# A change to a kernel

A Trainium2 kernel in Tile. Each change is traced through the code before it is run; then its result is given, and at the end why.

## The inputs

From the reference program:

~~~python
D_MODEL = 1024
BATCH = 1
SEQ = 128
DEPTH = 2
DEC_BATCH = 1
DEC_SEQ = 512
PAST_LEN = 128
GRID_W = 64
HEAD_DIM = 64
D_SSM = D_MODEL // 2
SSM_GROUP_CH = 16
SSM_GROUPS = D_SSM // SSM_GROUP_CH
SSM_STATE = 64
N_HEADS_WIN = D_MODEL // (2 * HEAD_DIM)
N_KV_WIN = N_HEADS_WIN // 4
GRP_WIN = N_HEADS_WIN // N_KV_WIN
N_HEADS_GLB = D_MODEL // (2 * HEAD_DIM)
N_KV_GLB = N_HEADS_GLB // 4
GRP_GLB = N_HEADS_GLB // N_KV_GLB
D_WIN = N_HEADS_WIN * HEAD_DIM
D_KV_WIN = N_KV_WIN * HEAD_DIM
D_GLB = N_HEADS_GLB * HEAD_DIM
D_KV_GLB = N_KV_GLB * HEAD_DIM
WINDOW = 128
WIN_BLK = 128
N_SUB = 1 + 2 * WINDOW // WIN_BLK
Q_BLK = 128
ROPE_BASE = 10000.0
D_FF = 4 * D_MODEL
LN_EPS = 1e-5
RMS_EPS = 1e-6
ATTN_SCALE = HEAD_DIM ** -0.5
DEEPNORM_ALPHA = (2.0 * DEPTH) ** 0.25
DEEPNORM_BETA = (8.0 * DEPTH) ** -0.25
NEG_INF = -1e30
IN_SIZES = (D_SSM, D_WIN, D_KV_WIN, D_KV_WIN, D_GLB, D_KV_GLB, D_KV_GLB, D_MODEL, D_MODEL, D_MODEL)
N_IN = sum(IN_SIZES)
~~~

The reference program's inputs, by name, type and shape:

~~~text
x_prompt: float32 [1, 128, 1024]
x_sample: float32 [1, 512, 1024]
state_ssm: float32 [1, 2, 2, 2, 32, 64]
cache_k_win: float32 [1, 2, 128, 2, 64]
cache_v_win: float32 [1, 2, 128, 2, 64]
cache_k_glb: float32 [1, 2, 128, 2, 64]
cache_v_glb: float32 [1, 2, 128, 2, 64]
c: float32 [1, 1024]
c_ctx: float32 [1024]
w_mod: float32 [2, 1024, 6144]
b_mod: float32 [2, 6144]
w_in: float32 [2, 1024, 5120]
ssm_lam_re: float32 [2, 2, 32, 64]
ssm_lam_im: float32 [2, 2, 32, 64]
ssm_log_step: float32 [2, 2, 32]
ssm_b_re: float32 [2, 2, 32, 64, 16]
ssm_b_im: float32 [2, 2, 32, 64, 16]
ssm_c_re: float32 [2, 2, 32, 16, 64]
ssm_c_im: float32 [2, 2, 32, 16, 64]
ssm_d: float32 [2, 512]
w_glu: float32 [2, 512, 512]
sink_win: float32 [2, 8]
q_norm_glb: float32 [2, 64]
k_norm_glb: float32 [2, 64]
w_br_ssm: float32 [2, 512, 1024]
w_br_win: float32 [2, 512, 1024]
w_br_glb: float32 [2, 512, 1024]
w_out: float32 [2, 1024, 1024]
ln1_g: float32 [2, 1024]
ln1_b: float32 [2, 1024]
w_up: float32 [2, 1024, 4096]
w_down: float32 [2, 4096, 1024]
ln2_g: float32 [2, 1024]
ln2_b: float32 [2, 1024]
~~~

## The kernel

This version passes the check below. Parts that the changes do not touch are left out, as marked.

~~~python
import concourse.bass as bass
import concourse.tile as tile
from concourse import mybir
F32 = mybir.dt.float32
F32R = mybir.dt.float32r
BF = mybir.dt.bfloat16
I32 = mybir.dt.int32
AF = mybir.ActivationFunctionType
ALU = mybir.AluOpType
AX = mybir.AxisListType
PSUM = bass.MemoryType.PSUM
DRAM = bass.MemoryType.DRAM
DEPTH = 2
NT = 5
D = 1024
NCH = 84
ALPHA = (2.0 * DEPTH) ** 0.25
LN_EPS = 1e-5
RMS_EPS = 1e-6
SCALE = 64 ** -0.5
WBUFS = 4
AHEAD = ((0, 1, 4, 2, 4, 1), (1, 0, 1, 2, 4, 1))
UA = 3
PREP = (0, 8, 0, 8)
AFF = 0
SPLITS = ((0, 3), (3, 5))
def net(tc, I, O, depth=DEPTH, dbg=None):
    nc = tc.nc
    V, S, G, T, SY = nc.vector, nc.scalar, nc.gpsimd, nc.tensor, nc.sync
    dbg = dbg or {}
    def ap(t, off, dims):
        return bass.AP(tensor=t.tensor, offset=t.offset + off, ap=[list(d) for d in dims])
    def bc(t, off, n):
        return ap(t, off, [[0, 128], [1, n]])
    def dump(name, t):
        if name in dbg:
            SY.dma_start(dbg[name], t)
    base = tc.alloc_tile_pool(name="base", bufs=1, reuse_waits="tile")
    dram = tc.alloc_tile_pool(name="dram", bufs=1, space=DRAM)
    ps = tc.alloc_tile_pool(name="ps", bufs=1, space=PSUM)
    def bank(tag, bufs):
        return ps.tile([128, 512], F32, name="p_" + tag, tag=tag, bufs=bufs)
    mlp = [False]
    turn = [0]
    def pg():
        turn[0] += 1
        return psc() if mlp[0] and turn[0] % 5 in (1, 3, 4) else bank("g", 2)
    def psc():
        return bank("sc", 3)
    def ppt():
        return bank("pt", 2)
    def ppv():
        return bank("pv", 1)
    late = []
    def const(name, shape, later=False):
        t = base.tile(shape, F32, name=name)
        if later:
            late.append((t, name))
        else:
            SY.dma_start(t, I[name])
        return t
    ident = const("ident", [128, 128])
    condT = const("condT", [128, 8, 2])
    bmodT = base.tile([128, 6, 8], F32, name="bmodT")
    lnT = const("lnT", [128, DEPTH, 4, 8], True)
    rope = const("rope", [128, 4, 3, 32], True)
    identb = base.tile([128, 128], BF, name="identb")
    V.tensor_copy(identb, ident)
    maskb = base.tile([128, 384], BF, name="maskb")
    mh = base.tile([128, 8], F32, name="mh")
    V.memset(mh, -0.5)
    scond = base.tile([128, 8, 32], F32, name="scond")
    V.memset(scond, 0.0)
    S.activation(scond[:, :, 0:2], condT, AF.Silu)
    modc = [base.tile([128, 6, 8, 2], F32, name="modc")] * depth
    affA = [base.tile([128, 2, 8, 2], F32, name="affA")] * depth
    affB = [base.tile([128, 2, 8, 2], F32, name="affB")] * depth
    x_d = dram.tile([640, D], F32, name="x_d")
    g_d = [dram.tile([4, D], F32, name=f"g_d{l}") for l in range(depth)]
    u_d = [dram.tile([4, 128, 8, NCH], F32, name=f"u_d{l}") for l in range(depth)]
    y_d = [dram.tile([512, 8, NCH], F32, name=f"y_d{l}") for l in range(depth)]
    q_d = [dram.tile([NT, 128, 512], F32, name=f"q_d{l}") for l in range(depth)]
    s_d = [dram.tile([2, 8, 128, NT * 128], F32, name=f"s_d{l}") for l in range(depth)]
    inop_d = [dram.tile([8, 128, 1024], F32, name=f"inop_d{l}") for l in range(depth)]
    ctab_d = [dram.tile([8, 128, 1024], F32, name=f"ctab_d{l}") for l in range(depth)]
    kk_d = [dram.tile([32, 16, 240], F32, name=f"kk_d{l}") for l in range(depth)]
    mg_d = [dram.tile([128, 32, 128], F32, name=f"mg_d{l}") for l in range(depth)]
    lam8 = [base.tile([128, 2, 2, 32], F32, name="lam8")] * depth
    wp = tc.alloc_tile_pool(name="wp", bufs=1, reuse_waits="tile")
    cnt = {"w": 0, "h": 0}
    def raw_tile(src):
        raw = wp.tile([128, 1024], F32, name="raw", tag="raw", bufs=4)
        SY.dma_start(raw, src)
        return raw
    def split(hi, lo, src, half=False):
        if half:
            S.activation(hi, src, AF.Copy, scale=0.5)
            V.scalar_tensor_tensor(lo, src, 0.5, hi, op0=ALU.mult, op1=ALU.subtract)
        else:
            S.activation(hi, src, AF.Copy)
            V.tensor_tensor(lo, src, hi, op=ALU.subtract)
    def wtile(src, K, slot=None):
        raw = raw_tile(src)
        out = []
        for i in range(2):
            if slot is not None:
                hi, lo = slot(), slot()
            else:
                hi = wp.tile([128, 512], F32R, name="whi", tag="whi", bufs=WBUFS)
                lo = wp.tile([128, 512], F32R, name="wlo", tag="wlo", bufs=WBUFS)
# ... lines 111 to 115 left out
    def cols(ws, a, b):
        return [(x_[:, a:b], y_[:, a:b]) for x_, y_ in ws]
    def tok(a, t0, t1):
        if not isinstance(a, tuple):
            return a[:, t0:t1, :]
        i = 0 if t0 < SPLITS[0][1] else 1
        return a[i][:, t0 - SPLITS[i][0]:t1 - SPLITS[i][0], :]
    def mm_fm(out, ws, acts, t0, t1, ks=None, first=True, last=True):
        n = len(acts)
        for k in ks or range(n):
            ah, al = acts[k]
            wh, wl = ws[k]
            T.matmul(out, wh, tok(ah, t0, t1), start=(first and k == 0), stop=False)
            T.matmul(out, wh, tok(al, t0, t1), start=False, stop=False)
            T.matmul(out, wl, tok(ah, t0, t1), start=False, stop=(last and k == n - 1))
    def mm_tm(out, ws, acts, t, first=True, last=True):
        n = len(acts)
        for k in range(n):
            ah, al = acts[k]
            wh, wl = ws[k]
            ah, al = (tok(z, t, t + 1)[:, 0] for z in (ah, al))
            T.matmul(out, ah, wh, start=(first and k == 0), stop=False)
            T.matmul(out, ah, wl, start=False, stop=False)
            T.matmul(out, al, wh, start=False, stop=(last and k == n - 1))
    def mods_steps(l, rounds, tmp, tmp2=None, acc=False):
        if rounds[0] == 0:
            SY.dma_start(bmodT, I["bmodT"][:, l])
        for r in rounds:
# ... lines 144 to 165 left out
            for q in range(4):
                vec = 2 * r + q // 2
                if vec in (2, 5):
                    P = slice(32 * q, 32 * q + 2)
# ... lines 170 to 175 left out
    def affine(l, w):
        sh, sc = (0, 1) if w == 0 else (3, 4)
        A, B = affA[l][:, w], affB[l][:, w]
        V.tensor_scalar(A, modc[l][:, sc], 1.0, None, op0=ALU.add)
        if w == 0 and l == 0:
            V.tensor_copy(B, modc[l][:, sh])
            return
        g, b = (lnT[:, l - 1, 2], lnT[:, l - 1, 3]) if w == 0 else (lnT[:, l, 0], lnT[:, l, 1])
        V.tensor_tensor(B, A, b.unsqueeze(2).to_broadcast([128, 8, 2]), op=ALU.mult)
        V.tensor_tensor(B, B, modc[l][:, sh], op=ALU.add)
        V.tensor_tensor(A, A, g.unsqueeze(2).to_broadcast([128, 8, 2]), op=ALU.mult)
    def new_h():
        return tuple(tuple(wp.tile([128, 8, t1 - t0, 128], F32R, name=n + str(i), tag=n + str(i), bufs=1)
                           for i, (t0, t1) in enumerate(SPLITS)) for n in ("hh", "hl"))
    def build_h(l, w, h, t, src, tp):
        hh, hl = h
        c = 0 if t == 0 else 1
        for half in range(2):
# ... lines 194 to 197 left out
            hf = tp.tile([128, 4, 128], F32, name="hf", tag="hf", bufs=2)
# ... lines 199 to 205 left out
            i = 0 if t < SPLITS[0][1] else 1
            ks, ti = slice(half * 4, half * 4 + 4), t - SPLITS[i][0]
            split(hh[i][:, ks, ti], hl[i][:, ks, ti], hf)
    def hacts(h):
        return [tuple(tuple(z[:, k] for z in p) for p in h) for k in range(8)]
    def ln_stat(st):
        mv = wp.tile([128, 2], F32, name="mv", tag="mv", bufs=3)
        V.bn_aggr(mv, st)
        ve = wp.tile([128, 3], F32, name="ve", tag="ve", bufs=3)
        V.tensor_scalar(mv[:, 1:2], mv[:, 1:2], LN_EPS, None, op0=ALU.add)
        V.tensor_copy(ve[:, 0:1], mv[:, 0:1])
        G.tensor_tensor(ve[:, 1:2], mv[:, 1:2], mh[:, 0:1], op=ALU.pow)
        return ve
    def ln_tile(z, st):
        ve = ln_stat(st)
        V.scalar_tensor_tensor(ve[:, 2:3], ve[:, 0:1], -1.0, ve[:, 1:2], op0=ALU.mult, op1=ALU.mult)
        S.activation(z, z, AF.Identity, scale=ve[:, 1:2], bias=ve[:, 2:3])
    def s5_prep(l, pp, after=None, use=None):
        pq = ppt
        def t32(name, n=1):
            return pp.tile([128, 32] if n == 1 else [128, n, 32], F32, name=f"{name}_{l}")
        lre, lim, lst = t32("lre"), t32("lim"), t32("lst")
        if after is not None:
            for z in (lre, lim, lst):
                G.tensor_copy(z[:, 0:1], after)
# ... lines 231 to 234 left out
        def tt(o, a, b, op):
            V.tensor_tensor(o, a, b, op=op)
        def ts(o, a, s1, s2, o0, o1=None):
            if o1 is None:
                V.tensor_scalar(o, a, s1, None, op0=o0)
            else:
                V.tensor_scalar(o, a, s1, s2, op0=o0, op1=o1)
        MAGIC = 12582912.0
        def poly(o, r, cs):
            ts(o, r, cs[0], cs[1], ALU.mult, ALU.add)
            for c in cs[2:]:
                tt(o, o, r, ALU.mult)
                ts(o, o, c, None, ALU.add)
        tmp = [t32(f"tmp{i}") for i in range(4)]
        ti = pp.tile([128, 32], I32, name=f"ti_{l}")
        def expm1(o, x, plus1=False):
            k, r, p2, q = tmp
            ts(k, x, 1.4426950408889634, MAGIC, ALU.mult, ALU.add)
# ... lines 253 to 269 left out
        step, xr, th, E, cm1, sn = (t32(n) for n in ("step", "xr", "th", "E", "cm1", "sn"))
        expm1(step, lst, plus1=True)
        tt(xr, lre, step, ALU.mult)
        tt(th, lim, step, ALU.mult)
# ... lines 274 to 293 left out
        Pw = pp.tile([128, 2, 9, 32], F32, name=f"Pw_{l}")
# ... lines 295 to 304 left out
        big = [pp.tile([128, 4, 32], F32, name=f"big{i}_{l}") for i in range(2)]
# ... lines 306 to 333 left out
        ec = pp.tile([128, 2, 8, 32], F32, name=f"ec_{l}")
        ei = pp.tile([128, 2, 8, 32], F32, name=f"ei_{l}")
# ... lines 336 to 339 left out
        dP = pp.tile([128, 8], F32, name=f"dP_{l}")
        SY.dma_start(dP, I["ssm_d"][:, l])
        delta = pp.tile([128, 16], F32, name=f"delta_{l}")
        SY.dma_start(delta, I["delta"])
        KK = pp.tile([128, 8, 144], F32, name=f"KK_{l}")
        yield
        for b in range(8):
            gs = slice(4 * b, 4 * b + 4)
            def pt(name, shape, bufs=1):
                return pp.tile(shape, F32, name=name, tag=f"{name}_{l}", bufs=bufs)
# ... lines 350 to 361 left out
            def vw(t, r_):
                return t[:, r_].unsqueeze(2).to_broadcast([128, 4, 8, 16])
            def ew(t, r_):
                return t[:, r_, :, gs].rearrange("p t g -> p g t").unsqueeze(3).to_broadcast([128, 4, 8, 16])
            def row():
                r = pp.tile([128, D], F32, name="prow", tag="row", bufs=3 if l else 6)
                return r.rearrange("p (r q t o) -> p r q t o", r=2, q=4, t=8)
# ... lines 369 to 375 left out
            PE_ = V if l else G
# ... lines 377 to 396 left out
            for r_ in range(2):
# ... lines 398 to 403 left out
                S.activation(io[:, r_], p.rearrange("p (a b) -> p a b", a=4), AF.Copy)
            if use is not None:
                use[0](b, io)
            else:
# ... lines 408 to 414 left out
    def phase_a(l, h):
        if l == 0:
            pp0 = tc.alloc_tile_pool(name="prep", bufs=1, side="right", reuse_waits="tile")
            s5_use = []
            prep = s5_prep(0, pp0, use=s5_use)
        qp = tc.alloc_tile_pool(name=f"qp{l}", bufs=1, reuse_waits="tile")
        def f10(name):
            return qp.tile([128, 4 * 8 * NCH], F32, name=name, tag="F10", bufs=2)
        if l == 0:
            xin = tc.alloc_tile_pool(name="xin", bufs=1, reuse_waits="tile")
            SY.dma_start(bmodT, I["bmodT"][:, 0])
            xt = xin.tile([128, NT, D], F32, name="xt")
            sel = xin.tile([128, 2], F32, name="sel")
            V.reduce_sum(sel, ident.rearrange("p (q z) -> p z q", q=4)[:, 0:2], axis=AX.X)
            h = new_h()
            H = hacts(h)
            ua, uz = [psc() for _ in range(UA)], [pg() for _ in range((UA + 1) // 2)]
            uacc = [(ua[f], uz[f // 2][:, f % 2 * 256:]) for f in range(UA)]
            def mods0(g_):
# ... lines 434 to 440 left out
                mrow = xin.tile([128, 512], F32, name="mtmp", tag="mtmp", bufs=1)
                S.activation(mrow, p, AF.Copy)
                pc = ppv()
                for b in range(4):
                    T.matmul(pc[:, 2 * b:2 * b + 2], mrow[:, b * 128:(b + 1) * 128], sel, start=True, stop=True)
                fs = slice(2 * g_, 2 * g_ + 2)
                V.tensor_tensor(modc[0][:, 0:2, fs], pc[:, 0:8].rearrange("p (v b c) -> p v b c", v=2, b=2),
                                bmodT[:, 0:2, fs].unsqueeze(3).to_broadcast([128, 2, 2, 2]), op=ALU.add)
# ... lines 449 to 456 left out
            uw = [wtile(I["w_u"][0, f], 8, lambda: xin.tile([128, 512], F32R, name="uw", tag="uw", bufs=4 * UA)) for f in range(UA)]
            for g_ in range(4):
                if g_ < 3:
                    mods0(g_ + 1)
                for k in range(2 * g_, 2 * g_ + 2):
                    hf = xin.tile([128, NT, 128], F32, name="hf", tag="hf", bufs=2)
# ... lines 463 to 479 left out
            mf = xin.tile([128, 384], F32, name="mf")
            SY.dma_start(mf, I["maskf"])
            V.tensor_copy(maskb, mf)
            xin.release()
        if l > 0:
            prep = iter(())
            H, uacc = hacts(h), []
        k0p = tc.alloc_tile_pool(name=f"k0{l}", bufs=1, reuse_waits="tile")
        sp = tc.alloc_tile_pool(name=f"sp{l}", bufs=1, reuse_waits="tile")
        st = sp.tile([128, NCH, 2, 32], F32, name="st")
        segs = ((0, 18), (18, 84))
        ubs = {}
        def load_u(b):
            ub = ubuf()[:, 0:8 * NCH].rearrange("p (a b) -> p a b", a=8)
            SY.dma_start(ub, u_d[l][b])
            return ub
        def ubuf():
            return sp.tile([128, 704], F32, name="ub", tag="ub", bufs=2)
        def s5_in(b, io):
            if b % 2 == 0:
                ubs[0] = load_u(b // 2)
            ub = ubs[0]
            for r_ in range(2):
                p = psc()
                for q in range(4):
                    T.matmul(p[:, q * NCH:(q + 1) * NCH], io[:, r_, q], ub[:, (b % 2) * 4 + q], start=True, stop=True)
                v = p[:, :4 * NCH].rearrange("p (g c) -> p c g", g=4)
                S.activation(st[0:64, 1:NCH, r_, 4 * b:4 * b + 4], v[0:64, 0:NCH - 1], AF.Copy)
                for a, e in segs:
                    V.tensor_copy(st[64:128, a + 1:e, r_, 4 * b:4 * b + 4], v[64:128, e - 1:a:-1])
# ... lines 510 to 512 left out
        for ft in range(4):
            ws = wtile(I["w_u"][l, ft], 8) if ft >= len(uacc) else None
            us = uall[:, ft]
            for c in (0, 17, 83):
                n = 2 if c == 17 else 1
                G.memset(us[:, :, c:c + n], 0.0)
            for i, (t0, t1) in enumerate(SPLITS):
                n = (t1 - t0) * 128
                p = uacc[ft][i] if ws is None else pg()
                if ws is not None:
                    mm_fm(p[:, :n], ws, H, t0, t1)
                v = p[:, :n].rearrange("p (c j) -> p j c", j=8)
# ... lines 525 to 533 left out
            for _ in range(PREP[ft]):
                next(prep, None)
        mlp[0] = False
        dump("u", u_d[l])
        def s5_states():
            for b in range(8) if l > 0 else ():
                io = sp.tile([128, 2, 4, 128], F32, name="tab", tag="tab", bufs=3)
# ... lines 541 to 545 left out
            M = sp.tile([128, 4, 2, 32], F32, name="l16")
# ... lines 547 to 554 left out
            def pairs(src, dst):
                for e, k, n in ((V, 0, 10), (G, 10, 10), (V, 20, 10), (V, 30, 11)):
                    x_, o = (st[:, c + 2 * k:c + 2 * (k + n) - 1:2] for c in (src, dst))
                    tm = ubuf()[:, 0:64 * n].rearrange("p (n a b) -> p n a b", a=2, b=32)
                    for xv, lv in ((x_, L0), (x_[:, :, ::-1], L1)):
                        e.tensor_tensor(tm, xv, lv.unsqueeze(1).to_broadcast([128, n, 2, 32]), op=ALU.mult)
                        e.tensor_tensor(o, o, tm, op=ALU.add)
            pairs(2, 3)
            SY.dma_start(st[:, 19], I["state0"][:, l])
            for s in range(31):
                a = sp.tile([128, 2, 2, 32], F32, name="sa", tag="sa", bufs=1)
                c = sp.tile([128, 2, 2, 32], F32, name="sb", tag="sb", bufs=1)
                ns = 2 if s < 8 else 1
                cur = 2 * s + (1 if ns == 2 else 19)
                def at(i):
                    return st[:, i:i + 1] if ns == 1 else st[:, i:i + 19:18]
                def lb(t):
                    return t.unsqueeze(1).to_broadcast([128, ns, 2, 32])
# ... lines 573 to 577 left out
            fin = sp.tile([128, 2, 2, 32], F32, name="fin", tag="sa", bufs=1)[:, 0].rearrange("p a b -> p (a b)")
# ... lines 579 to 589 left out
        qn = qp.tile([128, 2, 64], F32, name="qn")
        SY.dma_start(qn[:, 0], bc(I["q_norm_glb"], l * 64, 64))
        SY.dma_start(qn[:, 1], bc(I["k_norm_glb"], l * 64, 64))
        rq = qp.tile([128, 4, 2, 2, 32], F32, name="rq")
# ... lines 594 to 597 left out
        ssq = qp.tile([128, NT, 8], F32, name="ssq")
        kf, vf = [None, None], [None, None]
        def rope_apply(out, src, n, t, e, tab=None):
            C, S_ = (rope[:, t - 1, 0:1].unsqueeze(1), rope[:, t - 1, 1:3].unsqueeze(1)) if tab is None else \
                (tab[:, t - 1, 0].unsqueeze(1), tab[:, t - 1, 1].unsqueeze(1))
            tmp = ttmp()
            a, b_ = (z.rearrange("p h (a b) -> p h a b", a=2) for z in (tmp[:, 0:n], tmp[:, n:2 * n]))
            sv = src.rearrange("p h (a b) -> p h a b", a=2)
            V.tensor_tensor(a, sv, C.to_broadcast([128, n, 2, 32]), op=ALU.mult)
            V.tensor_tensor(b_, sv[:, :, ::-1, :], S_.to_broadcast([128, n, 2, 32]), op=ALU.mult)
            e.tensor_tensor(out, tmp[:, 0:n], tmp[:, n:2 * n], op=ALU.add)
        RE = (G if l == 0 else V, V)
        def ttmp():
            return qp.tile([128, 8, 64], F32, name="rt", tag="rt", bufs=2)
        def chunk(name, i):
            return wtile(I[name][l, 2 * i], 4) + wtile(I[name][l, 2 * i + 1], 4)
        def kv_gemm(i, side=iter(())):
            ws = chunk("w_kv", i)
            kp_ = (k0p, qp)[i]
            kf[i] = kp_.tile([128, NT, 2, 64], F32, name=f"kf{i}")
            vf[i] = kp_.tile([128, NT, 2, 64], F32, name=f"vf{i}")
            ksq = qp.tile([128, NT, 2], F32, name="ksq", tag="ksq", bufs=1)
# ... lines 620 to 629 left out
            if i == 1:
                kv = kf[i].rearrange("p t h d -> p (t h) d")
                r = ksq.rearrange("p t h -> p (t h)")
                V.tensor_scalar(r, r, 1.0 / 64, RMS_EPS, op0=ALU.mult, op1=ALU.add)
                G.tensor_tensor(r, r, mh[:, 0:1].to_broadcast([128, 2 * NT]), op=ALU.pow)
                V.tensor_tensor(kv, kv, r.unsqueeze(2).to_broadcast([128, 2 * NT, 64]), op=ALU.mult)
                V.tensor_tensor(kv, kv, qn[:, 1:2].to_broadcast([128, 2 * NT, 64]), op=ALU.mult)
            ta, tb = (z.rearrange("p (t h) (a b) -> p t h a b", t=4, a=2) for z in (ttmp(), ttmp()))
            kv = kf[i][:, 1:5].rearrange("p t h (a b) -> p t h a b", a=2)
            for h_ in range(2):
                V.tensor_tensor(ta[:, :, h_], kv[:, :, h_], rope[:, :, 0:1].to_broadcast([128, 4, 2, 32]), op=ALU.mult)
                V.tensor_tensor(tb[:, :, h_], kv[:, :, h_, ::-1], rope[:, :, 1:3], op=ALU.mult)
            V.tensor_tensor(kv, ta, tb, op=ALU.add)
            SY.dma_start(O["kw" if i == 0 else "kg"][l], kf[i][:, 0].rearrange("p h d -> p (h d)"))
            SY.dma_start(O["vw" if i == 0 else "vg"][l], vf[i][:, 0].rearrange("p h d -> p (h d)"))
        def q_gemm(i, dst, side=iter(()), cs=(0, 1)):
            for c in cs:
                ws = chunk("w_q", 2 * i + c)
                for t in range(NT):
                    p = pg()
                    mm_tm(p[:, 0:256], ws, H, t)
                    next(side, None)
                    qv = p[:, 0:256].rearrange("p (h d) -> p h d", h=4)
                    if i == 0:
                        o = dst[:, t * 512 + c * 256:t * 512 + c * 256 + 256].rearrange("p (h d) -> p h d", h=4)
                        if t == 0:
                            S.activation(o, qv, AF.Copy)
                        else:
                            rope_apply(o, qv, 4, t, RE[0])
                    else:
                        o = ttmp()
                        for j in range(4):
                            S.activation(o[:, 4 + j], qv[:, j], AF.Square, accum_out=ssq[:, t, 4 * c + j:4 * c + j + 1])
                        o = o[:, 0:4]
                        if t == 0:
                            V.tensor_tensor(o, qv, qn[:, 0:1].to_broadcast([128, 4, 64]), op=ALU.mult)
                        else:
                            rope_apply(o, qv, 4, t, RE[1], rq)
                        SY.dma_start(q_d[l][t, :, c * 256:(c + 1) * 256], o)
            if i == 1 and cs[-1] == 1:
                V.tensor_scalar(ssq, ssq, 1.0 / 64, RMS_EPS, op0=ALU.mult, op1=ALU.add)
                sv = ssq.rearrange("p a b -> p (a b)")
                G.tensor_tensor(sv, sv, mh[:, 0:1].to_broadcast([128, NT * 8]), op=ALU.pow)
        def gate(i, ft, out_fn, side=iter(())):
            ws = wtile(I["w_gate"][l, i * 8 + ft], 8)
            for t0, t1 in SPLITS:
                p = pg()
                n = (t1 - t0) * 128
                mm_fm(p[:, :n], ws, H, t0, t1)
                next(side, None)
                S.activation(out_fn(t0, t1), p[:, :n].rearrange("p (t n) -> p t n", n=128), AF.Tanh, scale=0.5)
        def gates_ahead(i, fts):
            for ft in fts:
                ws = wtile(I["w_gate"][l, i * 8 + ft], 8)
                for t0, t1 in SPLITS:
                    p = pg()
                    n = (t1 - t0) * 128
                    mm_fm(p[:, :n], ws, H, t0, t1)
                    z = qp.tile([128, 384], F32, name="gt", tag="gt", bufs=1)[:, 0:n]
                    S.activation(z, p[:, :n], AF.Tanh, scale=0.5)
                    SY.dma_start(s_d[l][i, ft, :, t0 * 128:t1 * 128], z)
                    yield
        qw = f10("qw")
        kv_gemm(0, prep)
        q_gemm(0, qw, prep)
        dump("qw", qw[:, 0:2560])
        for _ in prep:
            pass
        kv_gemm(1)
        if l == 0:
            pp0.release()
        if l == 0:
            fin = s5_states()
        nsink = qp.tile([128, 2, 8], F32, name="nsink")
        SY.dma_start(nsink[:, 0], bc(I["sink_win"], l * 8, 8))
        V.tensor_scalar(nsink[:, 1], nsink[:, 0], -1.0, None, op0=ALU.mult)
        def keys(i):
            KH = atp[0].tile([128, 2, 768], F32R, name="KH", tag="KH", bufs=1)
            KL = atp[0].tile([128, 2, 768], F32R, name="KL", tag="KL", bufs=1)
            VV = atp[0].tile([128, 6, 2, 128], F32R, name="VV", tag="VV", bufs=1)
            cc = atp[0].tile([128, 640 if i else 512], F32, name="P", tag="P", bufs=4)[:, 0:256].rearrange("p (a b) -> p a b", a=4)
            ck, cv = cc[:, 0:2], cc[:, 2:4]
            SY.dma_start(ck, I["cache"][l, 2 * i])
            SY.dma_start(cv, I["cache"][l, 2 * i + 1])
            KHv, KLv = (z.rearrange("p v (b n) -> p v b n", b=6) for z in (KH, KL))
            for its, dst in (([(0, b) for b in range(1, 5)], lambda z: z[:, 0, 1:5]),
                             ([(1, b) for b in range(1, 5)], lambda z: z[:, 1, 1:5]),
                             ([(v, b) for v in range(2) for b in (0, 5)], lambda z: z[:, :, 0:6:5])):
                p = ppt()
                for j, (v, b) in enumerate(its):
                    for w in range(2):
                        T.matmul(p[64 * w:64 * w + 64, j * 128:(j + 1) * 128], (ck if b == 5 else kf[i][:, b])[:, v], ident, start=True, stop=True)
                h_, l_ = dst(KHv), dst(KLv)
                pv = p.rearrange("p (b n) -> p b n", b=4) if len(h_.shape) == 3 else p.rearrange("p (v b n) -> p v b n", v=2, b=2)
                split(h_, l_, pv)
            split(VV[:, 0:5, :, 0:64], VV[:, 0:5, :, 64:128], vf[i])
            split(VV[:, 5, :, 0:64], VV[:, 5, :, 64:128], cv)
            return KH, KL, VV
        def queries(qt):
            qs = atp[0].tile([128, 8, 128], F32R, name="qs", tag="qs", bufs=2)
            p = ppt()
            for j in range(4):
                T.transpose(p[:, j * 128:(j + 1) * 128], qt[:, j * 128:(j + 1) * 128], ident)
            pv = p.rearrange("p (j n) -> p j n", j=4)
            S.activation(qs[0:64, 0::2], pv[0:64], AF.Copy, scale=SCALE)
            S.activation(qs[64:128, 1::2], pv[64:128], AF.Copy, scale=SCALE)
            V.scalar_tensor_tensor(qs[64:128, 0::2], pv[0:64], SCALE, qs[0:64, 0::2], op0=ALU.mult, op1=ALU.subtract)
            V.scalar_tensor_tensor(qs[0:64, 1::2], pv[64:128], SCALE, qs[64:128, 1::2], op0=ALU.mult, op1=ALU.subtract)
            return qs
        def attend(i, t, qs, KH, KL, VV, y):
            if t == 0:
                blks = (0,)
            elif i == 0:
                blks = tuple(b for b in (t - 1, t, t + 1) if 1 <= b <= 4) + (5,)
            else:
                blks = (1, 2, 3, 4, 5)
            runs = []
            n1 = 4 if len(blks) < 5 else 3
            for b in blks[:n1]:
                if runs and runs[-1][-1] == b - 1:
                    runs[-1].append(b)
                else:
                    runs.append([b])
            nb = len(blks)
            order = blks
            stat = atp[0].tile([128, 4, 8], F32, name="stat", tag="stat", bufs=2)
            ng, sm, sx, rs = (stat[:, j] for j in range(4))
            for v in range(2):
                po = ppv()
                for pr in range(2):
                    h0 = 4 * v + 2 * pr
                    hs = slice(h0, h0 + 2)
                    part = atp[0].tile([128, 2, 2], F32, name="part", tag="part", bufs=4)
                    pp = [psc(), psc()]
                    p5 = psc() if nb > 4 else None
                    n4 = 128 * min(nb, n1)
                    Ps = [atp[0].tile([128, 640 if i else 512], F32, name="P", tag="P", bufs=4) for _ in range(2)]
                    for z_ in range(2):
                        hd = h0 + z_
                        o = 0
                        for r in runs:
                            n = 128 * len(r)
                            c0 = 128 * r[0]
                            oo = pp[z_][:, o:o + n]
                            msk = i == 0 and t > 0 and r[0] < 5
                            T.matmul(oo, qs[:, hd], KH[:, v, c0:c0 + n], start=True, stop=False)
                            T.matmul(oo, qs[:, hd], KL[:, v, c0:c0 + n], start=False, stop=not msk)
                            if msk:
                                nm = 128 * sum(b < 5 for b in r)
                                m0 = 128 * (r[0] - t + 1)
                                T.matmul(oo[:, 0:nm], identb, maskb[:, m0:m0 + nm], start=False, stop=True)
                            o += n
                        if p5 is not None:
                            o5 = p5[:, 256 * z_:256 * z_ + 256]
                            T.matmul(o5, qs[:, hd], KH[:, v, 512:768], start=True, stop=False)
                            T.matmul(o5, qs[:, hd], KL[:, v, 512:768], start=False, stop=True)
                        V.reduce_max(part[:, 0, z_:z_ + 1], pp[z_][:, 0:n4], axis=AX.X, negate=True)
                    n0 = part[:, 0]
                    if i == 0:
                        V.tensor_tensor(ng[:, hs], n0, nsink[:, 1, hs], op=ALU.min)
                    else:
                        if p5 is not None:
                            V.reduce_max(part[:, 1], p5.rearrange("p (z n) -> p z n", z=2), axis=AX.X, negate=True)
                            V.tensor_tensor(n0, n0, part[:, 1], op=ALU.min)
                        V.tensor_tensor(ng[:, hs], n0, ssq[:, t, hs], op=ALU.mult)
                    for z_ in range(2):
                        oh = slice(h0 + z_, h0 + z_ + 1)
                        sc_ = ssq[:, t, oh] if i else 1.0
                        S.activation(Ps[z_][:, 0:n4], pp[z_][:, 0:n4], AF.Exp, scale=sc_, bias=ng[:, oh], accum_out=sm[:, oh])
                        if p5 is not None:
                            S.activation(Ps[z_][:, 384:640], p5[:, 256 * z_:256 * z_ + 256], AF.Exp, scale=sc_, bias=ng[:, oh], accum_out=sx[:, oh])
                    for z0 in range(0, nb, 2):
                        zs = range(z0, min(z0 + 2, nb))
                        n = 256 * len(zs)
                        p = ppt()
                        for z in zs:
                            for z_ in range(2):
                                T.transpose(p[:, (2 * (z - z0) + z_) * 128:(2 * (z - z0) + z_ + 1) * 128], Ps[z_][:, z * 128:(z + 1) * 128], ident)
                        ph = atp[0].tile([128, 512], F32R, name="ph", tag="ph", bufs=3)
                        pl = atp[0].tile([128, 512], F32R, name="pl", tag="pl", bufs=2)
                        split(ph[:, 0:n], pl[:, 0:n], p[:, 0:n])
                        for z in zs:
                            zc = slice(256 * (z - z0), 256 * (z - z0) + 256)
                            oo = po[:, 256 * pr:256 * pr + 256]
                            T.matmul(oo, VV[:, order[z], v], ph[:, zc], start=(z == 0), stop=False)
                            T.matmul(oo, VV[:, order[z], v], pl[:, zc], start=False, stop=(z == nb - 1))
                pz = po.rearrange("p (r z n) -> p r z n", r=2, z=2)
                yv = y[:, t, 2 * v:2 * v + 2]
                yt = atp[0].tile([128, 2, 128], F32, name="yt", tag="yt", bufs=2 if i else 1)
                S.activation(yt[0:64], pz[64:128, :, 0], AF.Copy)
                S.activation(yt[64:128], pz[0:64, :, 1], AF.Copy)
                V.tensor_tensor(yv[0:64], pz[0:64, :, 0], yt[0:64], op=ALU.add)
                V.tensor_tensor(yv[64:128], pz[64:128, :, 1], yt[64:128], op=ALU.add)
            if nb > 4:
                V.tensor_tensor(sm, sm, sx, op=ALU.add)
            if i == 0:
                V.tensor_tensor(sx, nsink[:, 0], ng, op=ALU.add)
                S.activation(sx, sx, AF.Exp)
                V.tensor_tensor(sm, sm, sx, op=ALU.add)
            V.reciprocal(rs, sm)
            rx = atp[0].tile([128, 640 if i else 512], F32, name="P", tag="P", bufs=4)[:, 0:512].rearrange("p (a b) -> p a b", a=8)
            S.activation(rx, rs.unsqueeze(2).to_broadcast([128, 8, 64]), AF.Copy)
            p = ppt()
            for j in range(4):
                T.transpose(p[:, j * 128:(j + 1) * 128], rx[:, 2 * j:2 * j + 2].rearrange("p a b -> p (a b)"), ident)
            V.tensor_tensor(y[:, t], y[:, t], p.rearrange("p (j n) -> p j n", j=4), op=ALU.mult)
        def qtile(i, t):
            if i == 0:
                return queries(qw[:, t * 512:(t + 1) * 512])
            qt = ttmp().rearrange("p a b -> p (a b)")
            SY.dma_start(qt, q_d[l][t])
            return queries(qt)
        def attend_all(i, K, y):
            qs = qtile(i, 0)
            for t in range(NT):
                nxt = qtile(i, t + 1) if t + 1 < NT else None
                attend(i, t, qs, *K, y)
                qs = nxt
        atp = [tc.alloc_tile_pool(name=f"atw{l}", bufs=1, side="right", reuse_waits="tile")]
        yw = qw[:, 0:2560].rearrange("p (t f n) -> p t f n", t=NT, f=4)
        attend_all(0, keys(0), yw)
        dump("yw", qw[:, 0:2560])
        ga = gates_ahead(1, range(sum(AHEAD[l][:4])))
        def fill(n):
            for _ in range(2 * n):
                next(ga, None)
        for c in range(2):
            fill(AHEAD[l][c])
            q_gemm(1, None, cs=(c,))
        fill(AHEAD[l][2])
        ysl = f10("ys").rearrange("p (g c) -> p g c", c=NCH)
        for b in range(8):
            if b % 2 == 0:
                ub = load_u(b // 2)
                if b > 0:
                    fill(1)
            mg = sp.tile([128, 4, 128], F32, name="mg", bufs=2)
            SY.dma_start(mg, mg_d[l][:, 4 * b:4 * b + 4])
            ct = sp.tile([128, 2, 4, 128], F32, name="tab", tag="tab", bufs=3)
            SY.dma_start(ct, ctab_d[l][b])
            p = pg()
            for q in range(4):
                o = p[:, q * NCH:(q + 1) * NCH]
                g_ = 4 * b + q
                T.matmul(o, mg[:, q], ub[:, (b % 2) * 4 + q], start=True, stop=False)
                for r_ in range(2):
                    T.matmul(o, ct[:, r_, q], st[:, :, r_, g_], start=False, stop=(r_ == 1))
            S.activation(ysl[:, 4 * b:4 * b + 4], p[:, :4 * NCH].rearrange("p (g c) -> p g c", g=4), AF.Copy)
            if b in (5, 7):
                g0 = 16 * (b == 7)
                for t in range(8):
                    SY.dma_start(ap(y_d[l], g0 * 16 * 8 * NCH + t * NCH, [[8 * NCH, 16], [128 * NCH, 16], [1, NCH]]),
                                 ysl[16 * t:16 * t + 16, g0:g0 + 16])
        fp = ppv()
        T.matmul(fp[0:64, 0:128], fin, ident, start=True, stop=True)
        fo = sp.tile([128, 1024], F32, name="fo", tag="tab", bufs=3)[0:64, 0:128]
        S.activation(fo, fp[0:64, 0:128], AF.Copy)
        for d in range(2):
            SY.dma_start(O["ssm"][l, d], fo[:, 64 * d:64 * d + 64])
        yT = f10("yT").rearrange("p (f t c) -> p f t c", f=4, t=8)
        SY.dma_start(yT, ap(y_d[l], 0, [[8 * NCH, 128], [128 * 8 * NCH, 4], [NCH, 8], [1, NCH]]))
        atp[0].release()
        sp.release()
        k0p.release()
        bp = tc.alloc_tile_pool(name=f"bp{l}", bufs=1, side="right", reuse_waits="tile")
        mt = bp.tile([128, 8, 640], F32, name="mt")
        mtv = mt.rearrange("p f (t n) -> p f t n", n=128)
        def t640(name):
            return bp.tile([128, NT, 128], F32, name=name, tag="t640", bufs=2)
        def new_act():
            a = bp.tile([128, NT, 128], F32R, name="act", tag="act", bufs=8)
            b = bp.tile([128, NT, 128], F32R, name="act", tag="act", bufs=8)
            return a, b
        def y_views(ft):
            v = yT[:, ft].rearrange("p t c -> p c t")
            return ((slice(0, 1), v[:, 1:17]), (slice(1, 5), v[:, 19:83]))
        def split_y(half):
            acts = []
            for ft in range(4):
                a, b = new_act()
                for ts_, v in y_views(ft):
                    av, bv = (z[:, ts_, :].rearrange("p a (c t) -> p (a c) t", t=8) for z in (a, b))
                    split(av, bv, v, half)
                acts.append((a, b))
            return acts
        def branch(i, acts, last=None, side=iter(()), ready={}):
            for i2 in range(4):
                ws = wtile(I["w_br"][l, i, i2], 4)
                for f in range(2):
                    ft = 2 * i2 + f
                    pre = i == 1 or ft in ready
                    sg = mtv[:, ft] if i == 1 else ready[ft] if pre else t640("sg")
                    if i == 0 and ft < sum(AHEAD[l][4:]):
                        SY.dma_start(sg.rearrange("p t n -> p (t n)"), s_d[l][0, ft])
                    elif not pre:
                        gate(i, ft, lambda t0, t1: sg[:, t0:t1])
                    for t0, t1 in SPLITS:
                        p = pg()
                        n = (t1 - t0) * 128
                        mm_fm(p[:, :n], cols(ws, f * 128, f * 128 + 128), acts, t0, t1)
                        next(side, None)
                        V.scalar_tensor_tensor(sg[:, t0:t1], sg[:, t0:t1], 1.0, p[:, :n].rearrange("p (t n) -> p t n", n=128), op0=ALU.add, op1=ALU.mult)
                    if i != 1:
                        G.tensor_tensor(mtv[:, ft], sg, mtv[:, ft], op=ALU.add)
                    if last is not None:
                        last(ft)
        def split_att(y):
            acts = []
            for ft in range(4):
                a, b = new_act()
                split(a, b, y[:, :, ft])
                acts.append((a, b))
            return acts
        aw = split_att(yw)
        atp[0] = tc.alloc_tile_pool(name=f"atg{l}", bufs=1, reuse_waits="tile")
# ... lines 945 to 948 left out
        mods = mods_steps(0, (1, 2), lambda: bp.tile([128, 512], F32, name="mtmp", tag="mtmp", bufs=1),
                          lambda: t640("br").rearrange("p t n -> p (t n)")[:, 0:512], acc=True) if l == 0 else iter(())
        n1 = sum(AHEAD[l][:4])
        for ft in range(n1):
# ... lines 953 to 957 left out
        dump("yT", yT)
        ya = split_y(False)
        for _ in gates_ahead(0, range(AHEAD[l][4])):
            pass
# ... lines 962 to 973 left out
        dump("ya", yT)
        ya = split_y(True)
        for _ in gates_ahead(0, range(AHEAD[l][4], sum(AHEAD[l][4:]))):
            pass
# ... lines 978 to 989 left out
        def msplit(ft):
            if not m:
                m.extend(new_h())
            for i, (t0, t1) in enumerate(SPLITS):
                split(m[0][i][:, ft], m[1][i][:, ft], mtv[:, ft, t0:t1], True)
        branch(2, split_att(yg), last=msplit, ready=ready)
        dump("m", mt)
# ... lines 997 to 1000 left out
    def phase_b(l, M):
        mp = tc.alloc_tile_pool(name=f"mp{l}", bufs=1, reuse_waits="tile")
        mlp[0] = True
        def rows(*srcs, scale=None):
            r = mp.tile([128, 2, D], F32, name="rows", tag="rows", bufs=1)
            for i, (src, off) in enumerate(srcs):
                SY.dma_start(r[:, i], bc(src, off, D))
            if scale is not None:
                S.activation(r, r, AF.Copy, scale=scale)
            return r[:, 0], r[:, 1]
        def slot():
            return mp.tile([128, NT, 128], F32R, name="ff", tag="ff", bufs=16).rearrange("p t n -> p (t n)")[:, 0:512]
        def late_row(src, off):
            r = [mp.tile([128, 512], F32, name="lrow", tag="lrow", bufs=4) for _ in range(2)]
            for i, z in enumerate(r):
                SY.dma_start(z, bc(src, off + 512 * i, 512))
                S.activation(z, z, AF.Copy, scale=ALPHA)
            return r
        def wout(c, kk, slot=None):
            return wtile(I["w_out"][l, 4 * c + kk], 2, slot)
        def kouter(pairs, acts):
            banks = [pg() for _ in range(NT)]
            n = len(acts)
            for kk in range(n // 2):
                ws = pairs(kk)
                for j in range(2):
                    k = 2 * kk + j
                    (wh, wl), (ah, al) = ws[j], acts[k]
                    for t in range(NT):
                        a_, b_ = (tok(z, t, t + 1)[:, 0] for z in (ah, al))
                        T.matmul(banks[t], a_, wh, start=(k == 0), stop=False)
                        T.matmul(banks[t], a_, wl, start=False, stop=False)
                        T.matmul(banks[t], b_, wh, start=False, stop=(k == n - 1))
            return banks
        ob = kouter(lambda kk: wout(0, kk), M)
        x = mp.tile([128, NT, D], F32, name="x")
        acc = mp.tile([128, NT, D], F32, name="acc")
# ... lines 1038 to 1044 left out
        RES = (V, V, G, G)
        def residual(t, c):
            if l > 0:
                cs = slice(c * 256, (c + 1) * 256)
                for r, op in ((rg_, ALU.mult), (rb_, ALU.add)):
                    RES[c].tensor_tensor(x[:, t, cs], x[:, t, cs], r[c // 2][:, c % 2 * 256:c % 2 * 256 + 256], op=op)
        st = [mp.tile([128, 4, 6], F32, name=f"bst{t}") for t in range(NT)]
        def gated(z, p, g, t, cs, e, tmp):
            V.tensor_tensor(tmp[:, t, cs], p, g[0 if t == 0 else 1][:, cs], op=ALU.mult)
            e.tensor_tensor(z[:, t, cs], z[:, t, cs], tmp[:, t, cs], op=ALU.add)
        def stats(z, t, c):
            V.bn_stats(st[t][:, c], z[:, t, c * 256:(c + 1) * 256])
        def out_part(t, c2, p, e):
            gated(x, p, g1, t, slice(c2 * 512, c2 * 512 + 512), e, acc)
            for c in (2 * c2, 2 * c2 + 1):
                stats(x, t, c)
# ... lines 1061 to 1069 left out
        for t in range(NT):
# ... lines 1071 to 1073 left out
            ln_tile(x[:, t], st[t])
            if h is None:
                h = new_h()
            build_h(l, 1, h, t, x[:, t], mp)
        h2 = hacts(h)
        nxt = []
        if l + 1 < depth:
            nxt = [mods_steps(l + 1, range(3), lambda: mp.tile([128, 512], F32, name="mtmp", tag="mtmp", bufs=1),
                              lambda: mp.tile([128, 4, 128], F32, name="hf", tag="hf", bufs=2).rearrange("p a b -> p (a b)")), s5_prep(l + 1, mp, x[:, NT - 1, D - 1:D])]
        calls = [0]
        def ahead():
            calls[0] += 1
            if nxt:
                it = nxt[calls[0] % len(nxt)]
                if next(it, it) is it:
                    nxt.remove(it)
        def up(e):
            ff = []
            for f in range(4):
# ... lines 1093 to 1095 left out
                a = mp.tile([128, NT, 128], F32R, name="ff", tag="ff", bufs=16)
                b = mp.tile([128, NT, 128], F32R, name="ff", tag="ff", bufs=16)
                for t0, t1 in SPLITS:
# ... lines 1099 to 1101 left out
                    r = mp.tile([128, 384], F32, name="rl", tag="rl", bufs=2)
# ... lines 1103 to 1108 left out
        def down_ws(e, c, kk, slot=None):
            return wtile(I["w_down"][l, e * 4 + 2 * c + kk], 2, slot)
        def down(e, ff):
            for c in range(2):
                def pairs(kk):
                    ws = down_ws(e, c, kk)
                    ahead()
                    return ws
                cs = slice(c * 512, (c + 1) * 512)
                for t, p in enumerate(kouter(pairs, ff)):
                    if e == 0:
# ... lines 1120 to 1126 left out
        for t in range(NT):
            for cs in (slice(0, 512), slice(512, 1024)):
                G.tensor_tensor(x[:, t, cs], x[:, t, cs], rg_[:, cs], op=ALU.mult)
                G.tensor_tensor(x[:, t, cs], x[:, t, cs], rb_[:, cs], op=ALU.add)
        for e in range(1, 8):
            if e == 7:
                g2 = rows(*((g_d[l], (2 + c) * D) for c in range(2)))
                for t in range(NT):
                    for cs in (slice(0, 512), slice(512, 1024)):
                        G.tensor_tensor(acc[:, t, cs], acc[:, t, cs], g2[0 if t == 0 else 1][:, cs], op=ALU.mult)
                        G.tensor_tensor(acc[:, t, cs], acc[:, t, cs], x[:, t, cs], op=ALU.add)
# ... lines 1138 to 1147 left out
        def slot2():
            if not spare:
                r = mp.tile([128, D], F32R, name="rw", tag="row", bufs=3)
                spare.extend((r[:, 0:512], r[:, 512:1024]))
            return spare.pop(0)
        ws = [sum([down_ws(7, c, kk, ((None, slot2 if l + 1 < depth else None), (slot, slot))[c][kk]) for kk in range(2)], []) for c in range(2)]
        hn = None
        if l + 1 == depth:
            rr = mp.tile([128, 2, D], F32, name="rr")
# ... lines 1157 to 1159 left out
        for t in range(NT):
            for c in range(2):
                p = pg()
                mm_tm(p, ws[c], ff, t)
                gated(acc, p, g2, t, slice(c * 512, c * 512 + 512), V if c else G, x)
                for c4 in (2 * c, 2 * c + 1):
                    stats(acc, t, c4)
            if l + 1 < depth:
                ln_tile(acc[:, t], st[t])
                if hn is None:
                    hn = new_h()
                build_h(l + 1, 0, hn, t, acc[:, t], mp)
                SY.dma_start(x_d[t * 128:(t + 1) * 128, :], acc[:, t])
            else:
                ve = ln_stat(st[t])
                o = O["xp"] if t == 0 else O["xs"][(t - 1) * 128:t * 128, :]
                for cs in (slice(0, 512), slice(512, 1024)):
                    z = acc[:, t, cs]
                    if cs.start and t < NT - 1:
# ... lines 1179 to 1190 left out
    for l in range(depth):
        M = phase_a(l, h)
# ... lines 1193 to 1195 left out
def pack(inp):
    import numpy as np
    def tiles_ft(w, c0, c1):
        a = w[:, :, c0:c1]
        L, K, n = a.shape
        a = a.reshape(L, K // 128, 128, n // 128, 128).transpose(0, 3, 2, 1, 4)
        return np.ascontiguousarray(a).reshape(L, n // 128, 128, K)
    def tiles_k4(w, c0, c1):
        a = w[:, :, c0:c1]
        L, K, n = a.shape
        a = a.reshape(L, K // 512, 4, 128, n // 256, 256).transpose(0, 4, 1, 3, 2, 5)
        return np.ascontiguousarray(a).reshape(L, (n // 256) * (K // 512), 128, 1024)
    f = np.float32
    A = {}
# ... lines 1210 to 1252 left out
_OUTS = [("xp", (128, 1024)), ("xs", (512, 1024)), ("ssm", (2, 2, 64, 64)),
         ("kw", (2, 128, 128)), ("vw", (2, 128, 128)), ("kg", (2, 128, 128)), ("vg", (2, 128, 128))]
def kernel(**inputs):
# ... lines 1256 to 1258 left out
    packed = pack({k: np.asarray(v) for k, v in inputs.items()})
    nc = bacc.Bacc("TRN2", target_bir_lowering=False, num_devices=1)
    arrays, I, O = {}, {}, {}
    for name, a in packed.items():
        arrays[f"in_{name}_dram"] = a
        I[name] = nc.dram_tensor(f"in_{name}_dram", a.shape, mybir.dt.from_np(a.dtype), kind="ExternalInput").ap()
    for i, (name, shape) in enumerate(_OUTS):
        O[name] = nc.dram_tensor(f"out_{i}_dram", shape, F32, kind="ExternalOutput").ap()
    with tile.TileContext(nc, schedule_with_timeline_sim=True) as tc:
        net(tc, I, O)
    r = run_bass_kernel_spmd(nc, [arrays], core_ids=[0])
    o = [r.results[0][f"out_{i}_dram"] for i in range(len(_OUTS))]
    return (o[0].reshape(1, 128, 1024), o[1].reshape(1, 512, 1024), o[2].reshape(1, 2, 2, 2, 32, 64),
            *[a.reshape(1, 2, 128, 2, 64) for a in o[3:]])
~~~

## The check

Each version is built for the chip and then run in the instruction-level simulator with its race detector on. The run must end, and the outputs must be finite and agree with the reference within bounds. A version can fail by a data race, a semaphore race, a deadlock, NaN or inf, wrong values, a read of memory that it has not written, or a refusal by the build. The simulator fills memory that was never written with NaN and refuses most reads of bytes that still belong to an earlier tile. Tile gives a tile its slot at its first write; tiles of one tag take their slots in the order in which the code first writes them, while other ready work may be reordered; a deadlock over slots is found when the kernel is built. The race detector takes semaphore waits and drains, with what follows from them, as order. Queue order serves between TensorE's matmuls and transposes, except in the row-tile case below; on another engine it does not order a compute instruction's write after an earlier compute instruction's read, whatever the distance. It also counts as data races, when nothing orders them, two engines on one PSUM bank and 32-partition quadrant, reads included; two matmuls from different row tiles of one tiling mode into one bank and quadrant; and two Pool instructions in which different Q7 cores both read or both write the same 16 partitions, the cores being counted from each operand's start partition. A wait on an engine's compute instruction covers its earlier compute instructions. Most reads of SBUF or PSUM bytes last written under another tensor's name are refused, padding included.

## Change 1, to the kernel above

~~~diff
--- before.py
+++ after.py
@@ -772,17 +772,24 @@
                             c0 = 128 * r[0]
                             oo = pp[z_][:, o:o + n]
                             msk = i == 0 and t > 0 and r[0] < 5
-                            T.matmul(oo, qs[:, hd], KH[:, v, c0:c0 + n], start=True, stop=False)
-                            T.matmul(oo, qs[:, hd], KL[:, v, c0:c0 + n], start=False, stop=not msk)
+                            T.matmul(oo, qs[:, hd], KH[:, v, c0:c0 + n], start=(o == 0), stop=False)
                             if msk:
                                 nm = 128 * sum(b < 5 for b in r)
                                 m0 = 128 * (r[0] - t + 1)
-                                T.matmul(oo[:, 0:nm], identb, maskb[:, m0:m0 + nm], start=False, stop=True)
+                                T.matmul(oo[:, 0:nm], identb, maskb[:, m0:m0 + nm], start=False, stop=False)
                             o += n
                         if p5 is not None:
-                            o5 = p5[:, 256 * z_:256 * z_ + 256]
-                            T.matmul(o5, qs[:, hd], KH[:, v, 512:768], start=True, stop=False)
-                            T.matmul(o5, qs[:, hd], KL[:, v, 512:768], start=False, stop=True)
+                            T.matmul(p5[:, 256 * z_:256 * z_ + 256], qs[:, hd], KH[:, v, 512:768], start=True, stop=False)
+                            T.matmul(p5[:, 256 * z_:256 * z_ + 256], qs[:, hd], KL[:, v, 512:768], start=False, stop=True)
+                    o = 0
+                    for r in runs:
+                        n = 128 * len(r)
+                        c0 = 128 * r[0]
+                        for z_ in range(2):
+                            zp = slice(64 * z_, 64 * z_ + 64)
+                            T.matmul(pp[z_][:, o:o + n], qs[zp, h0 + z_], KL[zp, v, c0:c0 + n], start=False, stop=(r is runs[-1]))
+                        o += n
+                    for z_ in range(2):
                         V.reduce_max(part[:, 0, z_:z_ + 1], pp[z_][:, 0:n4], axis=AX.X, negate=True)
                     n0 = part[:, 0]
                     if i == 0:
~~~

### Trace

1. The diff has one hunk, in `attend`.
- The `KH` matmul into `oo = pp[z_][:, o:o + n]` takes `start=(o == 0)` instead of `start=True`; the mask matmul takes `stop=False`.
- The two `p5` matmuls are rewritten without the name `o5`; operands and flags are unchanged.
- The `KL` matmul leaves the `z_` loop. A new loop over `runs`, then `z_`, issues it with `qs[zp, h0 + z_]` and `KL[zp, v, c0:c0 + n]`, `zp` being 0:64 or 64:128, into `pp[z_]` (tag `sc`, `bufs=3`).
- The `reduce_max` into `part[:, 0, z_]` moves after that loop. No tile, tag or semaphore is added.

2. Runs by hand. `n1` is 4 when `len(blks) < 5`, else 3.
- t=0, either i: runs `[[0]]`, n=128.
- i=0, t=1: blks (1,2,5), runs [1,2] at o=0, n=256 and [5] at o=256, n=128.
- i=0, t=2: blks (1,2,3,5), runs [1,2,3] at o=0, n=384 and [5] at o=384, n=128; t=3 has the same shape with [2,3,4].
- i=0, t=4: blks (3,4,5), one run with n=384, nm=256, m0=128*(3-4+1)=0.
- i=1, t>0: one run [1,2,3], n=384, with `p5` taking `KH[:, v, 512:768]`.
The new loop restarts at `o = 0` and adds the same n, so its columns match those of the `KH` loop. The largest end is 512, one bank, and `c0 + n` is at most 640+128 = 768, the width of `KL`.

3. Does the second run, now with `start=False`, add onto stale data? The Trainium skill's page "PSUM — Partial Sum Buffer" states that a first matmul clears the written-bits over the whole 2 KiB bank on the quadrants it writes, and that a later matmul without the flag overwrites where the bit is clear. For i=0, t=2: the `KH` matmul at o=0 has an output of 128 partitions, so all four quadrants of the bank of `pp[z_]` are cleared and columns 0:384 are set. The mask adds onto 0:384. The run [5] finds columns 384:512 clear and overwrites. `bank` makes each tile `[128, 512]` fp32, a full bank, so `pp[0]`, `pp[1]` and `p5` clear only their own bits.

4. Is `start=(o == 0)` sufficient for the delayed `KL` matmuls? After the `z_` loop, bits are set on 0:n4 of both banks and no later `start=True` names them; `p5` starts on a third bank. Both `KL` matmuls therefore accumulate on every run. Within `p5`, the z_=1 start clears the bits of columns 0:256 after the z_=0 group has ended, and the data stays. Each region still ends with one `stop=True` on the last run, a flag that page says changes nothing on hardware.

5. Which term is dropped? In `keys`, the matmul loop `for w in range(2)` writes the same transposed key into partitions 0:64 and 64:128, so `KH` and `KL` hold duplicates in both halves. In `queries`, `S.activation(qs[0:64, 0::2], pv[0:64], ...)` puts the high part of even heads on 0:64 and the `scalar_tensor_tensor` into `qs[64:128, 0::2]` puts their low part on 64:128. Odd heads are reversed: high on `qs[64:128, 1::2]`, low on `qs[0:64, 1::2]`. The old K=128 product with `KL` gave (qh+ql)·kl.

6. Does `zp` pick the high half? `h0 = 4 * v + 2 * pr` is 0, 2, 4, 6, always even. For z_=0 the head is even and `zp` is 0:64, the high part. For z_=1 the head is odd and `zp` is 64:128, again the high part. The product is qh·kl, and only ql·kl is lost, a product of two rounding residuals. `mm_fm` keeps exactly three terms, `wh·ah`, `wh·al`, `wl·ah`, which shows the size the check tolerates; the residual-times-residual term is second order in the rounding error of the split. Values stay within bounds.

7. Operand legality. The Trainium skill's page "TensorE: Matmul & The Clock Gate" requires the tile row to match the start partition of both operands, at 0, 32, 64 or 96. `qs[zp]` and `KL[zp]` both start at 0 for z_=0 and at 64 for z_=1. Both are `F32R` in SBUF; the output has 128 partitions from 0 and at most 384 columns. Shapes: lhsT [64,128], rhs [64,n], output [128,n]. Whether `F32R` has a further limit at K=64, the Trainium skill does not say; this remains a residual build risk, not a finding.

8. Row tiles and banks. The check counts two matmuls from different row tiles of one tiling mode into one bank and quadrant as a race. For i=0, t=2 the sequence is: rows 0:64 into `pp[0]` columns 0:384, rows 64:128 into `pp[1]` 0:384, rows 0:64 into `pp[0]` 384:512, rows 64:128 into `pp[1]` 384:512. `pp = [psc(), psc()]` gives two live tiles on two banks, and `zp` and `pp[z_]` share the index, so each bank sees one row tile. The preceding `KH` and mask matmuls into the same bank span all 128 rows, another tiling mode, and that skill page states that matmuls start and end in program order.

9. Bank rotation across trips. For i=0, slots of `sc` go (0,1), (2,0), (1,2): slot 0 is written from rows 0:64 at pr=0, then from rows 64:128 at pr=1. Is that pair ordered? The new tile in slot 0 is first written by the `KH` matmul, which waits for the release of the old tile. That release follows `reduce_max` and the `Exp` on `pp[0]`, each of which waited on the earlier `KL` write. A semaphore chain thus lies between the two row tiles. For i=1, t>0, three tiles are taken per trip and the same chain holds.

10. Deadlock over slots. First writes were `pp[0]`, `p5`, `pp[1]` and remain in that order, three live tiles against `bufs=3`. `pp[1]` needs a slot freed by the previous trip's `Exp`, which depends on nothing in the present trip. The `Exp` calls already needed `ng[:, hs]` from both heads, so delaying the z_=0 `reduce_max` adds no cycle.

11. The moved reads. `reduce_max` reads `pp[z_][:, 0:n4]` after its last `KL` write in program order, so Tile waits on that matmul; TensorE meanwhile may write only other banks. `part[:, 0, 0:2]` is written before `n0` is read. `qs` and `KL` are fully written by `queries` and `split(h_, l_, pv)`. No left-out lines decide any of this.

12. Weighing. Written-bits, indices, head parity, slots and reads all close. The riskiest new access is the pair of K=64 matmuls from row tiles 0 and 64, closed by `pp = [psc(), psc()]` with `pp[z_]` tied to `zp`, and by the release chain of step 9. What remains is a possible refusal of the half-height `F32R` operand or of the flags. The forecast is a pass.

Verdict before the run: it passes the check (chance of passing: 80 in 100).

### Result

The version passed the check. It also gave the right result on a Trainium2 chip.

## Why change 1 passed

A near version failed with a data race:

~~~text
PsumBankConflict: PSUM bank conflict (core 0): PE WRITE(p_sc_4672) and the earlier PE WRITE(p_sc_4672) both use PSUM bank 1, partitions 0-31, and nothing orders them: the earlier instruction is PE instruction #2323 and engine PE is only synchronized with PE instructions through #2307. PSUM collision: two Tensor Engine matmuls from different row tiles (stationary operands at SBUF partitions 0 and 64, tiling mode 64x128) write the same PSUM bank quadrant (partitions 0-127 and 0-127) without ordering. The PE array runs different row tiles of one tiling mode concurrently; on trn2 this is NRT error 1004 (PSUM_COLLISION) at 4 or more fp32 columns per matmul and silently wrong sums at 1-2 columns.
[cut]
~~~

From that version to this one:

~~~diff
--- before.py
+++ after.py
@@ -780,5 +780,6 @@
                             o += n
                         if p5 is not None:
-                            T.matmul(p5[:, 256 * z_:256 * z_ + 256], qs[:, hd], KH[:, v, 512:768], start=(z_ == 0), stop=False)
+                            T.matmul(p5[:, 256 * z_:256 * z_ + 256], qs[:, hd], KH[:, v, 512:768], start=True, stop=False)
+                            T.matmul(p5[:, 256 * z_:256 * z_ + 256], qs[:, hd], KL[:, v, 512:768], start=False, stop=True)
                     o = 0
                     for r in runs:
@@ -789,8 +790,4 @@
                             T.matmul(pp[z_][:, o:o + n], qs[zp, h0 + z_], KL[zp, v, c0:c0 + n], start=False, stop=(r is runs[-1]))
                         o += n
-                    if p5 is not None:
-                        for z_ in range(2):
-                            zp = slice(64 * z_, 64 * z_ + 64)
-                            T.matmul(p5[:, 256 * z_:256 * z_ + 256], qs[zp, h0 + z_], KL[zp, v, 512:768], start=False, stop=(z_ == 1))
                     for z_ in range(2):
                         V.reduce_max(part[:, 0, z_:z_ + 1], pp[z_][:, 0:n4], axis=AX.X, negate=True)
~~~

The riskiest lines are the new K=64 matmuls, `T.matmul(pp[z_][:, o:o + n], qs[zp, h0 + z_], KL[zp, v, c0:c0 + n], ...)`, whose operands start at partition 0 for `z_`=0 and at 64 for `z_`=1. The deciding rule stands in the message and in the Trainium skill, "PSUM — Partial Sum Buffer": matmuls from different row tiles of one tiling mode may not write one bank and quadrant unordered. The two agree, down to error 1004 at four or more fp32 columns.

Here `pp = [psc(), psc()]` gives two live tiles of a full bank each, and `pp[z_]` shares its index with `zp`, so the K=64 matmuls write each tile from one row tile only; the 128-row `KH` and mask matmuls are another tiling mode.

The near version applied the same split to `p5`, where both heads share one tile: columns 0:256 from partition 0 and columns 256:512 from partition 64. Disjoint columns do not separate them. The message names one tile, `p_sc_4672`, for both writes, with stationary operands at partitions 0 and 64; of the lines that differ, only the removed `if p5 is not None` loop writes one tile in that way. The passing version keeps `qs[:, hd]` with `KL[:, v, 512:768]` over all 128 rows for `p5`, where queue order serves.

The dropped term is only low times low, because `h0` is even and `zp` selects the high half.

The trace in hindsight. Step 8 decided it: `pp[z_]` and `zp` share the index, so each bank sees one row tile of the K=64 matmuls. Step 9 closed slot reuse, and step 6 the choice of the high half. Step 2 is false for i=0, t=3: the test `runs[-1][-1] == b - 1` joins block 5 to block 4, so the blocks (2,3,4,5) form one run with n=512, not [2,3,4] and [5]. Step 7's "at most 384 columns" is false for the same reason, since that `KL` matmul writes 512. Neither changes the verdict, because 512 fp32 columns are one bank and `c0 + n` is 256+512 = 768, the width of `KL`.

No step tested `p5` for row tiles; step 1 only recorded its operands as unchanged, and those 128-row operands are what separate this version from the near one.

The doubt of steps 7 and 12, a refusal of the K=64 `F32R` operands or of the flags, is settled by the build and by the right result on the chip. Step 6's claim on the size of ql·kl was an estimate by analogy with `mm_fm`, confirmed by the result for these inputs.

To carry over. When a matmul is cut to operands at partitions 0:64 and 64:128, list for each output PSUM tile which row tiles write it. A `[128, 512]` fp32 tile shared by columns, like `p5`, is still one bank.
